# A change to a kernel

A Trainium2 kernel in raw Bass for eight cores. Each change is traced through the code before it is run; then its result is given, and at the end why.

## The inputs

From the reference program:

~~~python
D_MODEL = 1024
BATCH = 1
SEQ = 128
DEPTH = 1
DEC_BATCH = 1
DEC_SEQ = 1024
PAST_LEN = 128
GRID_W = 64
N_ATT_HEADS = 8
ATT_HEAD_DIM = 64
ATT_WIDTH = N_ATT_HEADS * ATT_HEAD_DIM
WIN_ROWS = 8
WIN_COLS = 16
N_ML_HEADS = 4
ML_HEAD_DIM = 128
ML_WIDTH = N_ML_HEADS * ML_HEAD_DIM
MIX_WIDTH = ATT_WIDTH + ML_WIDTH
N_GATES = 4 * N_ML_HEADS
PROJ_WIDTH = 3 * ATT_WIDTH + 4 * ML_WIDTH + N_GATES
ML_CHUNK = 64
D_FF = 2816
CONV_WIDTH = 3
ROPE_THETA = 10000.0
Q_BLOCK = 128
EPS = 1e-6
kernel_name = 'hybrid_natten_mlstm_prefix_dit_step'
_drawn_inputs = setup_inputs
def setup_inputs(seed: int = 0) -> dict:
    key = jax.random.key(seed)
    ks = jax.random.split(key, 26)
    f32 = jnp.float32
    def nrm(k, shape, s=1.0):
        return jax.random.normal(k, shape, f32) * s
    L = DEPTH
    i_bias = nrm(ks[0], (L, 2, 1, N_ML_HEADS), 0.1)
    f_bias = jnp.linspace(3.0, 6.0, N_ML_HEADS, dtype=f32) + nrm(ks[1], (L, 2, 1, N_ML_HEADS), 0.1)
    b_gate = jnp.concatenate([i_bias, f_bias], axis=2).reshape(L, N_GATES)
    return {
        'x_prompt': nrm(ks[2], (BATCH, SEQ, D_MODEL)),
        'x_sample': nrm(ks[3], (DEC_BATCH, DEC_SEQ, D_MODEL)),
        'cache_k': nrm(ks[4], (DEC_BATCH, L, PAST_LEN, N_ATT_HEADS, ATT_HEAD_DIM)),
        'cache_v': nrm(ks[5], (DEC_BATCH, L, PAST_LEN, N_ATT_HEADS, ATT_HEAD_DIM)),
        'state_C': nrm(ks[6], (DEC_BATCH, L, 2, N_ML_HEADS, ML_HEAD_DIM, ML_HEAD_DIM), 0.1),
        'state_n': nrm(ks[7], (DEC_BATCH, L, 2, N_ML_HEADS, ML_HEAD_DIM), 0.1),
        'state_m': nrm(ks[8], (DEC_BATCH, L, 2, N_ML_HEADS), 0.5),
        'c': nrm(ks[9], (DEC_BATCH, D_MODEL)),
        'c_ctx': nrm(ks[10], (D_MODEL,)),
        'w_mod': nrm(ks[11], (L, D_MODEL, 6 * D_MODEL), 0.5 * D_MODEL ** -0.5),
        'b_mod': nrm(ks[12], (L, 6 * D_MODEL), 0.02),
        'norm1_g': 1.0 + nrm(ks[13], (L, D_MODEL), 0.02),
        'norm2_g': 1.0 + nrm(ks[14], (L, D_MODEL), 0.02),
        'w_in': nrm(ks[15], (L, D_MODEL, PROJ_WIDTH), D_MODEL ** -0.5),
        'b_gate': b_gate,
        'q_norm_g': 1.0 + nrm(ks[16], (L, ATT_HEAD_DIM), 0.02),
        'k_norm_g': 1.0 + nrm(ks[17], (L, ATT_HEAD_DIM), 0.02),
        'rpb': nrm(ks[18], (L, N_ATT_HEADS, 2 * WIN_ROWS - 1, 2 * WIN_COLS - 1), 0.1),
        'ml_norm_g': 1.0 + nrm(ks[19], (L, ML_WIDTH), 0.02),
        'w_out': nrm(ks[20], (L, MIX_WIDTH, D_MODEL), MIX_WIDTH ** -0.5),
        'w_up': nrm(ks[21], (L, D_MODEL, 2 * D_FF), D_MODEL ** -0.5),
        'conv_w': nrm(ks[22], (L, CONV_WIDTH, 2 * D_FF), CONV_WIDTH ** -0.5),
        'conv_b': nrm(ks[23], (L, 2 * D_FF), 0.02),
        'w_down': nrm(ks[24], (L, D_FF, D_MODEL), D_FF ** -0.5),
    }
def setup_inputs(seed=0):
    import zlib
    import numpy as np
    out = dict(_drawn_inputs(seed))
    spreads = {}
    factors = {'cache_k': 4.542,
     'cache_v': 3.4,
     'state_C': 8.0,
     'state_n': 8.0,
     'state_m': 8.0,
     'norm2_g': 8.0,
     'q_norm_g': 8.0,
     'k_norm_g': 8.203,
     'rpb': 49.611,
     'ml_norm_g': 25.117,
     'conv_b': 8.0}
    for name, (base, spread) in spreads.items():
        noise = np.random.default_rng([zlib.crc32(name.encode()), seed]).standard_normal(out[name].shape)
        drawn = base * np.exp(spread * noise) if base else spread * noise
        out[name] = __import__('jax').numpy.asarray(drawn.astype(out[name].dtype))
    for name, factor in factors.items():
        out[name] = (out[name] * factor).astype(out[name].dtype)
    return out
~~~

## The kernel

This version passes the check below. Parts that the changes do not touch are left out, as marked.

~~~python
from contextlib import ExitStack
import concourse.bass as bass
from concourse import mybir
F32 = mybir.dt.float32
F32R = mybir.dt.float32r
ALU = mybir.AluOpType
ACT = mybir.ActivationFunctionType
AX = mybir.AxisListType
CORES = 8
P = 128
D = 1024
KT = D // P
CTX = 128
LAT = 1024
GRID_W = 64
GRID_H = LAT // GRID_W
WIN_ROWS, WIN_COLS = 8, 16
# ... lines 18 to 24 left out
FT = FF // P
EPS = 1e-6
NEG = -1e30
BLK = 512
# ... lines 29 to 33 left out
TOK = 8 * P
TT = TOK // P
# ... lines 36 to 42 left out
RB = 32
DIRS = ((0, 0), (1, RB))
FAR_RING = 4
SC1, SH1, G1, SC2, SH2, G2 = range(6)
# ... lines 47 to 53 stand in the diff
def stream_order():
    out, at = [], [0]
    def mod(*blocks):
        out.extend(("m", b, k) for k in range(KT) for b in blocks)
# ... lines 58 to 78 left out
STREAM = stream_order()
PLACE = {e: n for n, e in enumerate(STREAM)}
SPLITS = sum(1 for e in STREAM if e[0] == "w")
IN_AT = [GATE_N + IN_N * n for n in range(7)]
# ... lines 83 to 87 left out
    slot, before, last = [], [], {}
# ... lines 89 to 97 left out
def late_turn(i):
    return LATE_PAIRS.index(i - i % 2)
RAW_START = PLACE["m", 4, 0] // 2
RAW_END = (PLACE["w", OUT_AT + S_MIX] + R) // 2
RAW_PLACES = range(R // 2)
START_PLACES = range(R_END // 2, (R_END + R_START) // 2)
PAIR_SLOT, PAIR_BEFORE = pair_slots((len(STREAM) + 1) // 2, ((0, [*START_PLACES, *RAW_PLACES]), (RAW_START, RAW_PLACES), (RAW_END, range(R_END // 2))))
LATE_SLOT, LATE_BEFORE = pair_slots(len(LATE_PAIRS), ((0, range(S_MIX // 2)), (S_MIX // 2, range(S_END // 2))))
# ... lines 106 to 113 stand in the diff
    return sum(1 for j in range(i + 1) if which(j) == value)
class Links:
    def __init__(self, eng, sem):
        self.eng, self.sem, self.k = eng, sem, 0
# ... lines 118 to 121 left out
class Weights:
    def __init__(self, nc, ctx, io):
        self.io = io
        self.raw = ctx.enter_context(nc.sbuf_tensor("raw_slices", [P, R, BLK], F32))
        sem = lambda name: ctx.enter_context(nc.semaphore(name))
        self.raw_in = [sem(f"raw_in{j}") for j in range((R_END + R_START) // 2)]
        self.mod_used, self.mod_taken = sem("mod_used"), sem("mod_taken")
# ... lines 129 to 134 left out
    def early(self, nc, ctx):
        self.hi = ctx.enter_context(nc.sbuf_tensor("high_slices", [P, S, BLK], F32R))
        self.lo = ctx.enter_context(nc.sbuf_tensor("low_slices", [P, S, BLK], F32R))
# ... lines 138 to 143 left out
    def raw_at(self, place, n=1):
        at = 2 * PAIR_SLOT[place // 2] + place % 2
# ... lines 146 to 148 left out
        else:
            ring, at = (self.raw, at) if at < R else (self.raw_more, at - R)
        return ring[:, at:at + n, :] if n > 1 else ring[:, at, :]
    def late_pair(self, q):
        at = 2 * LATE_SLOT[q]
        (hi, lo), at = (self.late_parts[0], at) if at < S_MIX else (self.late_parts[1], at - S_MIX)
        return hi[:, at:at + 2, :], lo[:, at:at + 2, :]
    def parts(self, i, cols=slice(0, BLK)):
        if i < OUT_AT:
            return self.hi[:, i % S, cols], self.lo[:, i % S, cols]
        hi, lo = self.late_pair(late_turn(i))
        return hi[:, i % 2, cols], lo[:, i % 2, cols]
    def load(self, sp, until):
        while 2 * self.loaded < min(until, len(STREAM)):
            q = self.loaded
            before = PAIR_BEFORE[q]
            for e in [] if before is None else STREAM[2 * before:2 * before + 2]:
                if e[0] == "w" and whole(e[1]):
                    sp.wait_ge(self.released, e[1] + 1)
# ... lines 168 to 174 stand in the diff
            self.loaded += 1
    def wait_raw(self, eng, e):
        q = PLACE[e] // 2
        eng.wait_ge(self.raw_in[PAIR_SLOT[q]], 16 * PAIR_SLOT[:q + 1].count(PAIR_SLOT[q]))
        return self.raw_at(PLACE[e])
    def wait_low(self, eng, i):
        if i >= OUT_AT:
            eng.wait_ge(self.late_lo, late_turn(i) + 1)
        else:
            pool = early_on_pool(i)
            eng.wait_ge(self.lo_pool if pool else self.lo_dve, count(early_on_pool, i, pool))
    def act(self, act, slices):
        for i in slices:
            raw = self.wait_raw(act, ("w", i))
            if i >= S:
                act.wait_ge(self.released, i - S + 1)
            act.activation(self.parts(i)[0], raw, ACT.Copy).then_inc(self.hi_act, 1)
    def low(self, eng, i):
        eng.wait_ge(self.hi_act, i + 1)
        hi, lo = self.parts(i)
        return eng.tensor_tensor(lo, self.raw_at(PLACE["w", i]), hi.bitcast(F32), ALU.subtract)
# ... lines 196 to 203 left out
    def wait_late(self, eng, q):
        self.wait_raw(eng, ("w", LATE_PAIRS[q]))
        if LATE_BEFORE[q] is not None:
            eng.wait_ge(self.released, LATE_PAIRS[LATE_BEFORE[q]] + 2)
        return self.late_pair(q)[0], self.raw_at(PLACE["w", LATE_PAIRS[q]], 2)
    def late_act(self, act, pairs):
        for q in pairs:
            act.activation(*self.wait_late(act, q), ACT.Copy).then_inc(self.late_hi, 1)
    def late_low(self, eng, pairs):
        for q in pairs:
            eng.wait_ge(self.late_hi, q + 1)
            hi, lo = self.late_pair(q)
            eng.tensor_tensor(lo, self.raw_at(PLACE["w", LATE_PAIRS[q]], 2), hi.bitcast(F32), ALU.subtract).then_inc(self.late_lo, 1)
def pair(pe, out, a, b, first, last):
    n = out.shape[1] // 2
    low = lambda: pe.matmul(out[:, 0:n], a[1], b[:, 0, :], start=False, stop=False)
    if not first:
        low()
    mm = pe.matmul(out, a[0], b, start=first, stop=last)
    return low() if first else mm
def three(pe, out, a, b, first, last):
    pe.matmul(out, a[0], b[0], start=first, stop=False)
    pe.matmul(out, a[0], b[1], start=False, stop=False)
    return pe.matmul(out, a[1], b[0], start=False, stop=last)
def block_of(k):
    return range(IN_AT[k], IN_AT[k] + IN_N)
COLS = {}
for _name, _n in (("c", KT), ("b_mod", 6 * KT), ("gains", 2 * KT), ("b_gate", 1), ("qk_gain", 2), ("ml_gain", MH), ("m_init", 1),
                  ("flag", 1), ("edge", 1), ("conv_w", 3 * 2 * FT), ("conv_b", 2 * FT)):
    COLS[_name] = slice(sum(s.stop - s.start for s in COLS.values()), sum(s.stop - s.start for s in COLS.values()) + _n)
N_COLS = COLS["conv_b"].stop
MATS = {}
for _name, _n in (("ident", P), ("swap", P), ("pairs", P), ("cos_q", OWN), ("sin_q", OWN)):
    MATS[_name] = slice(sum(s.stop - s.start for s in MATS.values()), sum(s.stop - s.start for s in MATS.values()) + _n)
N_MATS = MATS["sin_q"].stop
def project(nc, io, keep, w, right):
    with ExitStack() as ctx, ExitStack() as far:
        def sb(name, shape, dt=F32):
            return ctx.enter_context(nc.sbuf_tensor(name, shape, dt))
        def ps(name, n):
            return ctx.enter_context(nc.psum_tensor(name, [P, n], F32))
        def sem(name):
            return ctx.enter_context(nc.semaphore(name))
        cols, mats, modc = keep["cols"], keep["mats"], keep["mod"]
        w.early(nc, ctx)
        space = right.enter_context(nc.sbuf_tensor("tokens", [P, TT * (MW + MH * HD)], F32, side="right"))
        xT = space[:, 0:KT * TOK].rearrange("p (k n) -> p k n", k=KT)
        keep["k_ml"] = k_ml = space[:, 0:TT * MW].rearrange("p (t n) -> p t n", t=TT)
        keep["v_ml"] = v_ml = space[:, TT * MW:].rearrange("p (t h n) -> p t h n", t=TT, h=MH)
        h_far = far.enter_context(nc.sbuf_tensor("pj_h_far", [P, KT, 2, FAR], F32R, side="right"))
        far.close()
        keep["kT"] = kT = right.enter_context(nc.sbuf_tensor("keysT", [P, HP, KEYS], F32, side="right"))
        keep["v_at"] = v_at = right.enter_context(nc.sbuf_tensor("values", [P, AT, AW], F32, side="right"))
# ... lines 257 to 269 left out
        lf, li, run, row_tmp = (scratch[0:RW, j * TOK:(j + 1) * TOK] for j in range(4))
        gain = sb("pj_gain", [P, KT])
        csilu = keep["csilu"]
        acc = [sb(f"pj_mod_acc{j}", [P, BLK]) for j in range(2)]
# ... lines 274 to 280 stand in the diff
        res = sb("pj_own_result", [RW, 3, OWN])
        nat = keep["qT"][0:RW, :, :, :].rearrange("p a h n -> p (a h n)")[:, 0:6 * P].rearrange("p (a n) -> p a n", a=3)
        tiny = sb("pj_tiny", [RW, 8])
        two = ps("pj_two", 2 * BLK)
        rows = ps("pj_rows", 2 * BLK)
        unit = [ps(f"pj_unit{j}", BLK) for j in range(3)]
        spare = ps("pj_spare", BLK)
# ... lines 288 to 298 left out
        far_summed = sem("pj_far_summed")
        far_rstd = sem("pj_far_rstd")
        far_scaled = sem("pj_far_scaled")
# ... lines 302 to 308 stand in the diff
        h_hi = sem("pj_h_hi")
        far_shifted = sem("pj_far_shifted")
        h_lo_near = sem("pj_h_lo_near")
# ... lines 312 to 341 left out
        act_link = sem("pj_act_link")
# ... lines 343 to 345 left out
        KV_BANKS = 5
        ones, ident = keep["ones"], mats[:, MATS["ident"]]
        def near_or_far(k, t):
            if t < NT:
                return [h_near[:, k, part, t * P:(t + 1) * P] for part in range(2)]
            return [h_far[:, k, part, t * P - NEAR:(t + 1) * P - NEAR] for part in range(2)]
        @block.sync
        def _(sp):
            def load_x(j, tokens, done):
                sp.dma_start(xT[:, 2 * j:2 * j + 2, tokens], io["xT"][:, 2 * j:2 * j + 2, tokens]).then_inc(done[j], 16)
            for j in range(4):
                load_x(j, slice(0, NEAR), near_in)
            w.load(sp, PLACE["m", 4, 0])
            for j in range(4):
                load_x(j, slice(NEAR, TOK), far_in)
            w.load(sp, PLACE["m", 10, 0] + R)
        @block.gpsimd
        def _(pool):
            link = Links(pool, pool_link)
            w.pool(pool, range(GATE_N + KT))
            pool.wait_ge(w.released, IN_AT[MK] + KT)
# ... lines 367 to 373 left out
        def wait_kv(eng, b, t):
            if t == TT - 1:
                eng.wait_ge(w.released, IN_AT[b] + KT)
            else:
                eng.wait_ge(kv_done, (TT - 1) * (b - MV) + t + 1)
# ... lines 379 to 386 stand in the diff
            a = [rows[:, 0:BLK], rows[:, BLK:], unit[0][:, :], spare[:, :]] if b == MO else [two[:, 0:BLK], two[:, BLK:], unit[1][:, :], unit[2][:, :]]
            return [x[:, 0:2 * OWN] for x in a]
        def rms_cuts():
            n = 2 * OWN
            return [(slice(0, n), unit[0][:, 0:n]), (slice(n, 2 * n), spare[:, 0:n])]
        def token_bank(t):
            return (rows[:, 0:BLK], rows[:, BLK:], two[:, BLK:])[t % 3]
        def wait_tile(eng, b, t, done):
            if t == NT - 1:
                eng.wait_ge(w.released, IN_AT[b] + KT)
            else:
# ... lines 398 to 421 stand in the diff
                pe.wait_ge(added, j + 1)
# ... lines 423 to 430 stand in the diff
                return three(pe, out, w.parts(i, at), (h[:, k, 0, tokens], h[:, k, 1, tokens]), first, last)
            def gates_near(ks):
                for k in ks:
                    if k % 4 == 0:
                        w.wait_low(pe, k // 4)
                    pe.wait_ge(h_lo_near, k + 1)
                    gate_product(rows[:, 0:BLK], slice(0, BLK), k, h_near, k == 0, k == KT - 1)
                    gate_product(rows[:, BLK:NEAR], slice(BLK, NEAR), k, h_near, k == 0, False)
            def gates_far():
                for k in range(KT):
                    pe.wait_ge(h_lo_far, k + 1)
                    mm = gate_product(rows[:, NEAR:TOK], slice(0, FAR), k, h_far, False, k == KT - 1)
                    if k % 4 == 3:
                        mm.then_inc(w.released, 1)
            def sum_far():
                pe.wait_ge(far_added, KT - 1)
                pe.wait_ge(mod_read, 4)
                pe.matmul(spare[:, P:P + FAR], ones[:, :], far_sum, start=True, stop=True).then_inc(far_summed, 1)
            def token_tile(b, t, bank, last, ks=range(KT)):
                for k in ks:
                    if t == 0:
                        w.wait_low(pe, IN_AT[b] + k)
                    mm = three(pe, bank, near_or_far(k, t), w.parts(IN_AT[b] + k), k == 0, k == KT - 1)
                    if last:
                        mm.then_inc(w.released, 1)
                return mm
            def kv_block(b, first=0, between=lambda t: None):
                for t in range(first, TT):
                    n = TT * (b - MV) + t
                    if n >= KV_BANKS:
                        pe.wait_ge(kv_read, n - KV_BANKS + 1)
                    mm = token_tile(b, t, kv_bank(n), t == TT - 1)
                    if t < TT - 1:
                        mm.then_inc(kv_done, 1)
                    between(t)
            def own_block(b):
                for k in range(KT):
                    w.wait_low(pe, IN_AT[b] + k)
                    for c, bank in enumerate(own_banks(b)):
                        at = slice(c * P, c * P + P)
                        mm = pair(pe, bank, w.parts(IN_AT[b] + k, at), h_near[:, k, :, 0:OWN], k == 0, k == KT - 1)
# ... lines 472 to 477 left out
            def ak_turn(t):
                pe.wait_ge(ak_scaled, t + 1)
                if t >= 2:
                    pe.wait_ge(ak_read, t - 1)
# ... lines 482 to 505 stand in the diff
                pe.wait_ge(weigh, 1)
                pe.wait_ge(own_rows, 1)
                for t in range(1, TT):
                    pe.transpose(rows[:, (t - 1) * RW:t * RW], run[:, t * P:(t + 1) * P], ident[0:RW, 0:RW])
                for t in range(2):
# ... lines 511 to 517 stand in the diff
                    turn_weights()
            kv_block(MK, 0, beside_keys)
            pe.wait_ge(kv_read, 2 * TT - 1)
            own_block(MQ)
            pe.wait_ge(kv_read, 2 * TT)
            pe.wait_ge(turned_read, 1)
            pe.wait_ge(mod_read, 8)
# ... lines 525 to 533 left out
            for t in range(NT):
                wait_bank(t)
                mm = token_tile(AK, t, token_bank(t), t == NT - 1)
# ... lines 537 to 546 left out
            for t in range(NT):
                wait_bank(NT + t)
                mm = token_tile(AV, t, token_bank(NT + t), t == NT - 1)
# ... lines 550 to 553 left out
                if t == 1:
                    mod_columns(8)
                if t == NT - 1:
                    mod_columns(9)
        @block.scalar
        def _(act):
# ... lines 560 to 562 left out
            act.activation(csilu[:, :], cols[:, COLS["c"]], ACT.Silu).then_inc(silu_c, 1)
            for k in range(KT):
                act.wait_ge(near_in[k // 2], 16)
                if k >= 2:
                    act.wait_ge(added, k // 2)
                act.activation(sq[k % 2], xT[:, k, 0:NEAR], ACT.Square).then_inc(squared, 1)
# ... lines 569 to 576 stand in the diff
                act.wait_ge(hi_done, k + 1)
                act.activation(xT[:, k, tokens], xT[:, k, tokens], ACT.Identity, **at).then_inc(done, 1)
            def near(k):
                act.wait_ge(scaled, k + 1)
                act.wait_ge(gained, k // (KT // 2) + 1)
                set_h(k, slice(0, NEAR), h_near, h_hi, h_set)
# ... lines 583 to 594 left out
            for to, name in ((mats[:, :], "mats"), (cos[:, :, :, :], "cos"), (sin[:, :, :, :], "sin"), (keep["pick"][:, :, :], "pick")):
# ... lines 596 to 608 left out
            link.wait(act.activation(rstd[:, NEAR:], spare[:, P:P + FAR], ACT.Ln, scale=1.0 / D, bias=keep["eps"][:, 0:1]))
            act.activation(rstd[:, NEAR:], rstd[:, NEAR:], ACT.Exp, scale=-0.5).then_inc(far_rstd, 1)
            for k in range(KT):
                act.wait_ge(far_scaled, k + 1)
                set_h(k, slice(NEAR, TOK), h_far, far_hi, far_shifted)
            for to, name in ((li, "mask_i"), (lf, "mask_f")):
                act.dma_start(to, io[name]).then_inc(small_in, 16)
            def take_v(t):
                n = t
                wait_kv(act, MV, t)
                act.wait_ge(ones_set, 2)
                act.activation(v_ml[:, t, :, 0:MD], kv_bank(n).rearrange("p (h n) -> p h n", h=MH), ACT.Copy).then_inc(kv_read, 1)
            def take_k(t):
                n = TT + t
# ... lines 623 to 625 left out
                act.activation(k_raw[t % 2], kv_bank(n), ACT.Copy, scale=MD ** -0.5).then_inc(kv_read, 1)
# ... lines 627 to 629 left out
            link.wait(act.activation(row_tmp, row_tmp, ACT.Exp, scale=-1.0))
# ... lines 631 to 633 left out
            for t in range(4, TT - 1):
                take_v(t)
            w.act(act, block_of(MK))
            take_v(TT - 1)
# ... lines 638 to 642 left out
            act.activation(keep["rows"][:, 0:OWN], nat[:, 1, 0:OWN], ACT.Copy, scale=-1.0).then_inc(own_exp, 1)
            act.activation(keep["rows"][:, OWN:2 * OWN], nat[:, 1, 0:OWN], ACT.Exp, scale=-1.0, bias=tiny[:, 4:5]).then_inc(own_exp, 1)
            act.activation(keep["rows"][:, 2 * OWN:3 * OWN], nat[:, 2, 0:OWN], ACT.Exp, scale=-1.0).then_inc(own_exp, 1)
            for t in range(TT - 1):
                take_k(t)
            w.act(act, block_of(MQ))
            take_k(TT - 1)
            w.act(act, block_of(MO))
            act.wait_ge(w.released, IN_AT[MQ] + KT)
            for c, bank in enumerate(own_banks(MQ)):
                act.activation(keep["q_ml"][:, c, :], bank[:, 0:OWN], ACT.Copy).then_inc(own_read, 1)
            w.act(act, block_of(AQ))
            act.wait_ge(w.released, IN_AT[MO] + KT)
            for c, bank in enumerate(own_banks(MO)):
                act.activation(keep["o_gate"][:, c, :], bank[:, 0:OWN], ACT.Copy).then_inc(own_read, 1)
            w.act(act, block_of(AK))
            act.wait_ge(w.released, IN_AT[AQ] + KT)
            act.wait_ge(k_rope, TT)
            for c, bank in enumerate(own_banks(AQ)):
                act.activation(q_raw[:, c * OWN:(c + 1) * OWN], bank[:, 0:OWN], ACT.Copy).then_inc(own_read, 1)
# ... lines 663 to 669 left out
            def take_ak(t):
                act.wait_ge(ak_turned, t + 1)
                act.activation(kT[:, :, t * P:(t + 1) * P], unit[1 + t % 2][:, :].rearrange("p (h n) -> p h n", h=HP), ACT.Identity,
                               scale=cols[:, COLS["qk_gain"]][:, 1:2]).then_inc(ak_read, 1)
            def take_av(t):
                wait_tile(act, AV, t, av_done)
                act.activation(v_at[:, t, :], token_bank(NT + t), ACT.Copy).then_inc(av_read, 1)
# ... lines 677 to 680 left out
            for at, bank in rms_cuts():
                op = act.activation(rms_r[:, at], bank, ACT.Ln, scale=1.0 / AD, bias=keep["eps"][:, 0:1])
            link.wait(op)
            act.activation(rms_r, rms_r, ACT.Exp, scale=-0.5).then_inc(rms_rstd, 1)
# ... lines 685 to 695 left out
        def _(dve):
# ... lines 697 to 699 left out
            dve.memset(ones[:, :], 1.0).then_inc(ones_set, 1)
            dve.memset(nat[:, :, :], 0.0)
            dve.memset(keep["qT"][AD:P, 0, :, :], 0.0)
            dve.wait_ge(silu_c, 1)
            def mod_block(b, ks=range(KT)):
# ... lines 705 to 711 stand in the diff
                        dve.tensor_scalar(to, raw, csilu[:, 0:1], None, ALU.mult).then_inc(w.mod_used, 1)
                    else:
                        dve.wait_ge(w.mod_used, turn * KT + k)
                        dve.scalar_tensor_tensor(out=to, in0=raw, scalar=csilu[:, k:k + 1], in1=to, op0=ALU.mult, op1=ALU.add).then_inc(w.mod_used, 1)
            for j in range(KT // 2):
                dve.wait_ge(squared, 2 * j + 2)
                if j >= 2:
# ... lines 719 to 725 stand in the diff
                dve.tensor_tensor(xT[:, k, 0:NEAR], xT[:, k, 0:NEAR], rstd[:, 0:NEAR], ALU.mult).then_inc(scaled, 1)
            def scale_far(k):
                dve.tensor_tensor(xT[:, k, NEAR:], xT[:, k, NEAR:], rstd[:, NEAR:], ALU.mult).then_inc(far_scaled, 1)
            def low_near(k):
                dve.wait_ge(h_set, k + 1)
                dve.tensor_tensor(h_near[:, k, 1, :], xT[:, k, 0:NEAR], h_near[:, k, 0, :].bitcast(F32), ALU.subtract).then_inc(h_lo_near, 1)
# ... lines 732 to 734 left out
            def add_far(ks):
                for k in ks:
# ... lines 737 to 740 left out
            def gain_of(part):
                mod_take(2 * part, 2 * part + 1)
                dve.wait_ge(mod_read, 2 * part + 2)
                at = slice(part * KT // 2, (part + 1) * KT // 2)
# ... lines 745 to 759 stand in the diff
            low_near(1)
            mod_block(2, range(1, 3))
            low_near(2)
            mod_block(2, range(3, 5))
# ... lines 764 to 770 stand in the diff
            low_near(5)
            add_far(range(4, 6))
# ... lines 773 to 779 stand in the diff
                scale_far(k)
                low_far(k - 1)
            low_far(KT - 1)
# ... lines 783 to 789 stand in the diff
            dve.scalar_tensor_tensor(out=li[:, :], in0=rows[0:RW, :], scalar=bias[0:RW], in1=li[:, :], op0=ALU.add, op1=ALU.add)
            link.wait(dve.tensor_scalar(run[:, :], rows[64:64 + RW, :], bias[64:64 + RW], None, ALU.add))
            dve.scalar_tensor_tensor(out=row_tmp, in0=run[:, :], scalar=-1.0, in1=run[:, :], op0=ALU.mult, op1=ALU.max).then_inc(soft_in, 1)
            mod_block(5, range(4))
# ... lines 794 to 821 left out
            mod_block(5, range(4, KT))
            def rope(t):
                dve.wait_ge(kv_read, TT + t + 1)
# ... lines 825 to 829 left out
                c = cos[:, t:t + 1, :, :].to_broadcast([P, MH, 2, 32])
# ... lines 831 to 841 left out
            mod_block(6)
# ... lines 843 to 845 left out
            dve.tensor_copy(keep["w_cols"][:, :, :], rows[:, 0:(TT + 1) * RW].rearrange("p (t r) -> p t r", r=RW)).then_inc(turned_read, 1)
            dve.memset(keep["qT"][0:AD, 1, :, :], 0.0)
            mod_take(5)
            mod_block(7)
# ... lines 850 to 856 left out
            def add_own(b, to):
                for c, bank in enumerate(own_banks(b)):
                    dve.wait_ge(own_read, (MQ, MO, AQ).index(b) * 4 + c + 1)
# ... lines 860 to 889 left out
            mod_block(8, range(4))
            sum_ak(1)
            scale_ak(1)
            mod_block(8, range(4, KT))
# ... lines 894 to 896 left out
            for b in range(2):
                at = slice(AD * b, AD * b + AD)
# ... lines 899 to 905 left out
            mod_block(9)
# ... lines 907 to 909 left out
def mix(nc, io, keep, w):
    with ExitStack() as ctx:
        def sb(name, shape, dt=F32):
            return ctx.enter_context(nc.sbuf_tensor(name, shape, dt))
        def sem(name):
            return ctx.enter_context(nc.semaphore(name))
        cols, mats, ones, pick = keep["cols"], keep["mats"], keep["ones"], keep["pick"]
# ... lines 917 to 925 left out
        kw = [sb(f"mx_kw{j}", [P, TT - 1, MD]) for j in range(2)]
# ... lines 927 to 936 left out
        acc = keep["mod_acc"] = [keep[name][:, :, :].rearrange("p h n -> p (h n)")[:, 0:BLK] for name in ("q_ml", "o_gate")]
# ... lines 938 to 960 left out
        both = sem("mx_both")
# ... lines 962 to 984 left out
        def row(n):
# ... lines 986 to 991 left out
        def _(sp):
            def load_bias(n):
                if n >= 3:
                    sp.wait_ge(biased, n - 2)
                for rows in (slice(0, QT // 16 * 16), slice(QT // 16 * 16, QT)):
                    sp.dma_start(bias[n % 3][rows, :], io["bias"][n][rows, :]).then_inc(bias_in[n % 3], 16)
            sp.dma_start(causal[:, :, :, :], io["causal"]).then_inc(causal_in, 16)
            sp.dma_start(state[:, :, :, :], io["start"]).then_inc(start_in, 16)
            for n in range(3):
                load_bias(n)
            sp.dma_start(io["new_k"], kT[:, :, 0:OWN]).then_inc(outs, 16)
            sp.dma_start(io["new_v"], v_at[:, 0:2, :]).then_inc(outs, 16)
            sp.dma_start(io["new_m"], keep["m_out"][:, :]).then_inc(outs, 16)
            ahead = PLACE["m", MOD_BLOCKS - 2, 0] + R
            w.load(sp, ahead // 2 * 2)
            sp.wait_ge(state_done, N)
            sp.dma_start(io["new_state"], state[:, :, :, :]).then_inc(outs, 16)
            for n in range(UNITS):
                if n + 3 < UNITS:
                    load_bias(n + 3)
                w.load(sp, (ahead + sum(m < n for m in MOD_AT)) // 2 * 2)
            w.load(sp, (ahead + 2 * KT) // 2 * 2)
            sp.wait_ge(outs, 64)
        @block.gpsimd
        def _(pool):
            for n in range(N):
                if n >= 2:
                    pool.wait_ge(upd_done, n - 1)
                h, r = n // 2, row(n)
                pool.tensor_tensor(kw[n % 2][:, :, :], k_ml[:, 1:TT, h * MD:(h + 1) * MD],
                                   w_cols[:, 0:TT - 1, r:r + 1].to_broadcast([P, TT - 1, MD]), ALU.mult).then_inc(kw_done, 1)
        @block.tensor
        def _(pe):
# ... lines 1025 to 1028 left out
            def update(n):
# ... lines 1030 to 1032 left out
                for t in range(1, TT):
                    mm = pe.matmul(one[n % 2][:, 0:HD], kw[n % 2][:, t - 1, :], v_ml[:, t, n // 2, :], start=(t == 1), stop=(t == TT - 1))
# ... lines 1035 to 1041 left out
            def read_out(n):
# ... lines 1043 to 1049 left out
                for part, (v, c) in enumerate((([v_ml[:, t, h, 0:MD] for t in range(2)], state[:, r, h, 0:MD]), ([ones[:, :]] * 2, n_rep[n % 2][:, :]))):
                    o = out[:, part * OWN:(part + 1) * OWN]
# ... lines 1052 to 1095 left out
            def head_sums(c):
# ... lines 1097 to 1099 left out
                pe.matmul(one[3][:, 0:2 * OWN], ones[:, :], hsq[:, 2 * c:2 * c + 2, :].rearrange("p h n -> p (h n)"), start=True, stop=True).then_inc(h_sum, 1)
# ... lines 1101 to 1126 left out
        def _(act):
            link = Links(act, act_link)
            def spread(n):
# ... lines 1130 to 1132 left out
                act.activation(bc[n % 3][:, :], bank(0, n, NR), ACT.Copy).then_inc(bc_read, 1)
# ... lines 1134 to 1136 left out
            def spread_n(n):
# ... lines 1138 to 1140 left out
                act.activation(n_rep[n % 2][:, :], ones[:, :], ACT.Identity, scale=state[:, n % 2, n // 2, MD:HD]).then_inc(n_done, 1)
            for t in range(2):
                act.wait_ge(turned, t + 1)
                act.activation(k_own[:, :, t, :], one[2 + t][:, :].rearrange("p (h n) -> p h n", h=MH), ACT.Copy).then_inc(turned_read, 1)
# ... lines 1145 to 1150 left out
            def exps(n):
                act.wait_ge(biased, n + 1)
                p = prob[n % 3][0:QT, :]
                act.activation(p, p, ACT.Exp, scale=-1.0, bias=low[0:QT, n:n + 1], accum_out=total[0:QT, n:n + 1]).then_inc(expd, 1)
            def take_probs(n):
# ... lines 1156 to 1158 left out
                act.activation(probT[n % 2], one[n % 2][:, 0:AT * QT].rearrange("p (t n) -> p t n", t=AT), ACT.Copy).then_inc(taken, 1)
            def take_head(n):
                act.wait_ge(summed, n + 1)
                act.wait_ge(inverted, n + 1)
                act.activation(heads[0:QT, n % 2, n // 2 * AD:(n // 2 + 1) * AD], one[2 + n % 2][0:QT, 0:AD], ACT.Identity, scale=total[0:QT, n:n + 1])\
                   .then_inc(heads_taken, 1)
            for n in range(UNITS + 4):
# ... lines 1166 to 1171 left out
                if n in PRE_TURNS:
                    w.late_act(act, [PRE_TURNS.index(n)])
# ... lines 1174 to 1176 left out
                if n == GATED - 2:
                    act.wait_ge(h_sum_read, 2)
                    link.wait(act.activation(den[:, 0, :, :], den[:, 0, :, :], ACT.Ln, scale=1.0 / MD, bias=keep["eps"][:, 0:1]))
                    act.activation(den[:, 0, :, :], den[:, 0, :, :], ACT.Exp, scale=-0.5).then_inc(h_rstd, 1)
                if n == GATED + 1:
                    act.wait_ge(h_out, 1)
                    act.activation(mixed[:, HP:, 0, :], num[:, 1, :, :], ACT.Copy).then_inc(ml_hi, 1)
        @block.vector
        def _(dve):
            link = Links(dve, vec_link)
            dve.wait_ge(causal_in, 16)
            def log_weights(n):
# ... lines 1189 to 1191 left out
                for t in range(2):
                    a = w_cols[:, TT - 1 + t, row(n):row(n) + 1]
# ... lines 1194 to 1234 left out
            def mod_slice(j):
                b, k = MOD_BLOCKS - 2 + j // KT, j % KT
                raw = w.wait_raw(dve, ("m", b, k))
                a = acc[j // KT]
                if j == KT:
                    dve.wait_ge(h_out, 1)
                if k == 0:
                    op = dve.tensor_scalar(a, raw, keep["csilu"][:, 0:1], None, ALU.mult)
                else:
                    dve.wait_ge(w.mod_used, mod_turn(b) * KT + k)
                    op = dve.scalar_tensor_tensor(out=a, in0=raw, scalar=keep["csilu"][:, k:k + 1], in1=a, op0=ALU.mult, op1=ALU.add)
                op.then_inc(w.mod_used, 1)
# ... lines 1247 to 1257 left out
            for n in range(UNITS + 4):
# ... lines 1259 to 1266 left out
                if n in MOD_AT:
                    mod_slice(MOD_AT.index(n))
                if n - 1 in PRE_TURNS:
                    w.late_low(dve, [PRE_TURNS.index(n - 1)])
# ... lines 1271 to 1284 left out
def finish(nc, io, keep, w):
    with w.more, ExitStack() as ctx:
        def sb(name, shape, dt=F32):
            return ctx.enter_context(nc.sbuf_tensor(name, shape, dt))
        def sem(name):
            return ctx.enter_context(nc.semaphore(name))
# ... lines 1291 to 1345 left out
        def _(sp):
            sp.dma_start(xo[:, :, :], io["x_own"]).then_inc(x_in, 16)
            w.load(sp, len(STREAM))
            for first, end in ((0, 4), (4, 7), (7, KT)):
                sp.wait_ge(y_done, end)
                sp.dma_start(io["y"][:, first:end, :], y[:, first:end, :]).then_inc(y_out, 16)
            sp.wait_ge(y_out, 48)
# ... lines 1353 to 1360 left out
        def _(pe):
            def rank(out, i, c, x, first, last):
                at = slice(c * P, c * P + P)
                return pair(pe, out[:, c, 0:2 * OWN], w.parts(i, at), x, first, last)
# ... lines 1365 to 1368 left out
            def by_columns(out, slices, xs, first, done):
                for c in range(4):
                    for n, i in enumerate(slices):
                        if c == 0:
                            w.wait_low(pe, i)
                        mm = rank(out, i, c, xs(n), first and n == 0, n == len(slices) - 1)
# ... lines 1375 to 1386 left out
            for k in range(KT):
                pe.wait_ge(squared, k + 1)
                mm = pe.matmul(banks[0][:, 0, 0:OWN], keep["ones"][:, :], sq[:, k, :], start=(k == 0), stop=(k == KT - 1))
            mm.then_inc(summed, 1)
            for j in range(KT):
                mm = pe.matmul(banks[1][:, 0, j:j + 1], keep["mod_acc"][j // 4][:, j % 4 * P:(j % 4 + 1) * P], keep["ones"][:, 0:1], start=True, stop=True)
            mm.then_inc(g2_out, 1)
            for b in range(U):
# ... lines 1395 to 1398 left out
                for k in range(KT):
# ... lines 1400 to 1402 left out
                    if whole(i):
                        raw = w.wait_raw(pe, ("w", i))
                        for c in range(4):
                            mm = pe.matmul(banks[b % 2][:, c, 0:OWN], raw[:, c * P:(c + 1) * P], h2_whole[:, WHOLE.index(k), :], start=False, stop=(k == KT - 1))
# ... lines 1407 to 1411 left out
            for d in range(2):
                pe.wait_ge(u_done, U - 1 + d)
                rest = FT - KT if d else FT
                for f in range(rest):
# ... lines 1416 to 1422 left out
            by_columns(banks[(U + 1) % 2], range(SPLITS - KT, SPLITS), lambda n: g[:, rest + n, :, :], False, y_cols)
        @block.scalar
        def _(act):
# ... lines 1426 to 1429 left out
            for half in range(2):
                act.wait_ge(heads_turned, half + 1)
                act.activation(mixed[:, 0:HP, 0, half * QT:(half + 1) * QT], turned_bank(half), ACT.Copy).then_inc(heads_hi, 1)
# ... lines 1433 to 1439 left out
            link.wait(act.activation(rstd[:, :], banks[0][:, 0, 0:OWN], ACT.Ln, scale=1.0 / D, bias=keep["eps"][:, 0:1]))
            act.activation(rstd[:, :], rstd[:, :], ACT.Exp, scale=-0.5).then_inc(rstd_done, 1)
            for k in range(KT):
# ... lines 1443 to 1445 left out
                if k in WHOLE:
                    act.activation(h2_whole[:, WHOLE.index(k), :], xn[:, k, :], ACT.Identity, bias=modc[:, m:m + 1]).then_inc(h2_set, 1)
            w.late_act(act, EARLY[6:])
            def take_lows(b):
# ... lines 1450 to 1452 left out
                act.activation(lows[b % 2][:, :, :], banks[b % 2][:, :, OWN:2 * OWN], ACT.Copy).then_inc(lows_read, 1)
            def centre(b):
# ... lines 1455 to 1457 left out
                for c in range(4):
# ... lines 1459 to 1461 left out
                    act.activation(conv[b % 2][:, c, :], u[b % 2][:, c, :], ACT.Identity, scale=cols[:, tap:tap + 1], bias=cols[:, off:off + 1])\
# ... lines 1463 to 1466 left out
            def high_g(b):
                act.wait_ge(g_done, b + 1)
                act.activation(g[:, 2 * b:2 * b + 2, 0, :], gx[b % 2][:, :, :], ACT.Copy).then_inc(g_hi, 1)
# ... lines 1470 to 1482 left out
        def _(dve):
            link = Links(dve, vec_link)
            def gated(out, tiles, acc, gate, done, x):
                for part in range(2):
                    for j in tiles:
                        m = mod_at(gate, j)
                        op = dve.scalar_tensor_tensor(out=out[:, j, :], in0=acc[:, j % 4, part * OWN:(part + 1) * OWN], scalar=modc[:, m:m + 1],
                                                      in1=(out if part else x)[:, j, :], op0=ALU.mult, op1=ALU.add)
                        if part:
                            op.then_inc(done, 1)
                    if not part:
                        link.wait(op)
            def gated_by_columns(out, acc, gate, done, x, cols_done, end, beside=lambda k: None):
                for c in range(4):
                    dve.wait_ge(*((cols_done, c + 1) if c < 3 else (w.released, end)))
                    gated(out, [4 + c], acc, gate, done, x)
# ... lines 1499 to 1501 left out
            for half in range(2):
                at = slice(half * QT, (half + 1) * QT)
# ... lines 1504 to 1513 left out
            def low_h2(k):
# ... lines 1515 to 1518 left out
                if k in WHOLE:
                    dve.wait_ge(h2_set, WHOLE.index(k) + 1)
                    pad = h2_whole[:, WHOLE.index(k), CTX_AT - 1:CTX_AT]
# ... lines 1522 to 1531 left out
            at = slice(G2 * KT, (G2 + 1) * KT)
# ... lines 1533 to 1572 left out
def token_lists(core):
# ... lines 1574 to 1576 left out
    lo, hi = LAT, 0
    for q in range(a, e):
# ... lines 1579 to 1581 left out
        lo, hi = min(lo, rs * GRID_W + cs), max(hi, (rs + WIN_ROWS - 1) * GRID_W + cs + WIN_COLS)
    lo, hi = min(lo, a), max(hi, e)
    assert hi - lo <= NEAR
    more = NEAR - (hi - lo)
    lo, more = lo - min(more, lo), more - min(more, lo)
    hi += more
    before, after = np.arange(a - 1, -1, -1), np.arange(e, LAT)
    nb, na = a - lo, hi - e
    return np.concatenate([np.arange(a, e), before[:nb], after[:na], before[nb:], after[na:]])
def core_constants(core):
# ... lines 1592 to 1594 left out
    cos, sin = np.ones((TOK, 2, 32), f), np.zeros((TOK, 2, 32), f)
    at = np.arange(TOK)
    if core < LATENT_CORES:
# ... lines 1598 to 1601 left out
        for g, p in enumerate((tokens // GRID_W, tokens % GRID_W)):
            ang = p.astype(f)[:, None] * freq[None, :]
            cos[:, g], sin[:, g] = np.cos(ang), np.sin(ang)
# ... lines 1605 to 1610 left out
    tile = lambda x: x.reshape(TT, P, 2, 32).transpose(1, 0, 2, 3)
# ... lines 1612 to 1635 left out
        at = np.nonzero((kr >= rs) & (kr < rs + WIN_ROWS) & (kc >= cs) & (kc < cs + WIN_COLS))
# ... lines 1637 to 1641 left out
def lay_out(inp):
# ... lines 1643 to 1648 left out
    part = lambda n: w_mod[:, n * D:(n + 1) * D]
# ... lines 1650 to 1656 left out
    for place, first in ((0, 0), (RB, 2 * MH), (64, MH), (64 + RB, 3 * MH)):
# ... lines 1658 to 1678 left out
    for core in range(CORES):
# ... lines 1680 to 1695 left out
def program(nc, io):
    with ExitStack() as ctx, ExitStack() as right:
        keep = {}
        def keeping(name, shape, dt=F32, to=ctx):
            keep[name] = to.enter_context(nc.sbuf_tensor("keep_" + name, shape, dt))
# ... lines 1701 to 1744 left out
~~~

## The check

Each version is built for the chip and then run in the instruction-level simulator with its race detector on. The run must end, and the outputs must be finite and agree with the reference within bounds. A version can fail by a data race, a semaphore race, a deadlock, NaN or inf, wrong values, a read of memory that it has not written, or a refusal by the build. The simulator fills memory that was never written with NaN and refuses most reads of bytes that still belong to an earlier tile. The race detector takes semaphore waits and drains, with what follows from them, as order. Queue order serves between TensorE's matmuls and transposes, except in the row-tile case below; on another engine it does not order a compute instruction's write after an earlier compute instruction's read, whatever the distance. It also counts as data races, when nothing orders them, two engines on one PSUM bank and 32-partition quadrant, reads included; two matmuls from different row tiles of one tiling mode into one bank and quadrant; and two Pool instructions in which different Q7 cores both read or both write the same 16 partitions, the cores being counted from each operand's start partition. A wait on an engine's compute instruction covers its earlier compute instructions. Most reads of SBUF or PSUM bytes last written under another tensor's name are refused, padding included.

## Change 1, to the kernel above

~~~diff
--- before.py
+++ after.py
@@ -47,7 +47,7 @@
 MOD_BLOCKS = 6 * D // BLK
 GATE_N, IN_N, UP_BLOCKS, DOWN_N = 2, KT, 2 * FF // BLK, FT
 MV, MK, MQ, MO, AQ, AK, AV = range(7)
-MOD_ON_TENSOR = (1,)
+MOD_ON_TENSOR = (0, 1, 3, 4)
 S, S_MIX, S_END = 10, 10, 14
 R, R_END, R_START = 12, 26, 12
 WHOLE = (KT - 2, KT - 1)
@@ -106,8 +106,9 @@
 def mod_at(part, k):
     return k // 4 * 2 * 4 + part * 4 + k % 4 if part in (SC1, SH1) else part * KT + k
 MOD_ON_VECTOR = [b for b in range(MOD_BLOCKS) if b not in MOD_ON_TENSOR]
+TENSOR_MODS = [e[1:] for e in STREAM if e[0] == "m" and e[1] in MOD_ON_TENSOR]
 def mod_turn(b):
-    return (MOD_ON_TENSOR if b in MOD_ON_TENSOR else MOD_ON_VECTOR).index(b)
+    return MOD_ON_VECTOR.index(b)
 def early_on_pool(i):
     return i % 2 == 1 and i < GATE_N + KT
 def count(which, i, value=True):
@@ -168,7 +169,7 @@
                 elif e[0] == "w":
                     self.wait_low(sp, e[1])
                 elif e[1] in MOD_ON_TENSOR:
-                    sp.wait_ge(self.mod_taken, mod_turn(e[1]) * KT + e[2] + 1)
+                    sp.wait_ge(self.mod_taken, TENSOR_MODS.index(e[1:]) + 1)
                 else:
                     sp.wait_ge(self.mod_used, mod_turn(e[1]) * KT + e[2] + 1)
             sp.dma_start(self.raw_at(2 * q, 2), self.io["stream"][:, 2 * q:2 * q + 2, :]).then_inc(self.raw_in[PAIR_SLOT[q]], 16)
@@ -274,7 +275,6 @@
         q_gain = sb("pj_q_gain", [P, 1])
         cos = sb("pj_cos", [P, TT, 2, 32])
         sin = sb("pj_sin", [P, TT, 2, 32])
-        mod_row_at = cos[0:1, :, :, :].rearrange("p t g f -> p (t g f)")
         half = sb("pj_half", [P, AH])
         ak_sum = sb("pj_ak_sum", [P, NT, AH])
         own = keep["q_ml"][0:RW, 0:2, :]
@@ -302,7 +302,6 @@
         far_hi = sem("pj_far_hi")
         gained = sem("pj_gained")
         h_set = sem("pj_h_set")
-        mod_row = sem("pj_mod_row")
         cols_done = sem("pj_cols_done")
         mod_read = sem("pj_mod_read")
         scaled = sem("pj_scaled")
@@ -379,8 +378,6 @@
         def mod_out(blocks):
             at = slice(4 * blocks[0], 4 * blocks[-1] + 4)
             return (spare if blocks[0] < 8 else two)[:, at], at
-        def mod_row_bank(b):
-            return unit[0][0:1, :]
         def kv_bank(n):
             return (unit[0][:, :], unit[1][:, :], unit[2][:, :], two[:, 0:BLK], two[:, BLK:])[n % KV_BANKS]
         def own_banks(b):
@@ -398,24 +395,21 @@
                 eng.wait_ge(done, t + 1)
         @block.tensor
         def _(pe):
-            def mod_slices(b, ks):
+            def mod_direct(blocks, ks=range(KT)):
                 for k in ks:
-                    raw = w.wait_raw(pe, ("m", b, k))
-                    pe.matmul(mod_row_bank(b), csilu[:, k:k + 1], raw, start=(k == 0), stop=(k == KT - 1)).then_inc(w.mod_taken, 1)
-            def mod_columns(*blocks):
-                if blocks[0]:
-                    pe.wait_ge(mod_read, blocks[0])
-                if blocks[-1] in MOD_ON_TENSOR:
-                    pe.wait_ge(mod_row, mod_turn(blocks[-1]) + 1)
-                for b in blocks:
-                    if b not in MOD_ON_TENSOR:
-                        pe.wait_ge(w.mod_used, (mod_turn(b) + 1) * KT)
-                    row = b in MOD_ON_TENSOR
-                    for j in range(4):
-                        at = slice(j * P, (j + 1) * P)
-                        part = mod_row_at[:, at] if row else acc[mod_turn(b) % 2][:, at]
-                        mm = pe.matmul(mod_out((b,))[0][:, j:j + 1], part, ones[0:1 if row else P, 0:1], start=True, stop=True)
-                    mm.then_inc(cols_done, 1)
+                    for b in blocks:
+                        raw = w.wait_raw(pe, ("m", b, k))
+                        for j in range(4):
+                            mm = pe.matmul(mod_out((b,))[0][:, j:j + 1], raw[:, j * P:(j + 1) * P], csilu[:, k:k + 1],
+                                           start=(k == 0 and j == 0 and b == blocks[0]), stop=(k == KT - 1 and j == 3 and b == blocks[-1]))
+                        mm.then_inc(w.mod_taken, 1)
+            def mod_columns(b):
+                pe.wait_ge(w.mod_used, (mod_turn(b) + 1) * KT)
+                pe.wait_ge(mod_read, b // 4 * 4 if b < 4 else b)
+                for j in range(4):
+                    part = acc[mod_turn(b) % 2][:, j * P:(j + 1) * P]
+                    mm = pe.matmul(mod_out((b,))[0][:, j:j + 1], part, ones[:, 0:1], start=True, stop=True)
+                mm.then_inc(cols_done, 1)
             pe.wait_ge(ones_set, 1)
             pe.wait_ge(silu_c, 1)
             for j in range(KT // 2):
@@ -423,8 +417,7 @@
                 for at in (slice(0, BLK), slice(BLK, NEAR)):
                     mm = pe.matmul(two[:, at], ones[:, :], sq_sum[j % 2][:, at], start=(j == 0), stop=(j == KT // 2 - 1))
                 mm.then_inc(summed, 1)
-            mod_slices(1, range(KT))
-            mod_columns(0, 1)
+            mod_direct((0, 1))
             def gate_product(out, tokens, k, h, first, last):
                 i = k // 4
                 at = slice(k % 4 * P, k % 4 * P + P)
@@ -482,24 +475,31 @@
                 for hp in range(HP):
                     mm = pe.transpose(unit[1 + t % 2][:, hp * P:(hp + 1) * P], ak_norm[t % 2][:, hp * P:(hp + 1) * P], ident)
                 mm.then_inc(ak_turned, 1)
-            first, rest = range(KT // 2), range(KT // 2, KT)
-            for k in first:
+            def v_chunk(k):
+                pe.wait_ge(h_hi, k + 1)
+                w.wait_low(pe, IN_AT[MV] + k)
+                hi, lo = w.parts(IN_AT[MV] + k)
+                for t in range(KV_BANKS):
+                    for part in (hi, lo):
+                        pe.matmul(kv_bank(t), near_or_far(k, t)[0], part, start=(k == 0 and part is hi), stop=False)
                 pe.wait_ge(h_lo_near, k + 1)
                 for t in range(KV_BANKS):
-                    token_tile(MV, t, kv_bank(t), False, [k])
-                if k < 2:
-                    gates_near([k])
-            mod_columns(2, 3)
-            gates_near([2, 3])
-            for k in rest:
-                pe.wait_ge(h_lo_near, k + 1)
-                for t in range(KV_BANKS):
-                    mm = token_tile(MV, t, kv_bank(t), False, [k])
+                    mm = pe.matmul(kv_bank(t), near_or_far(k, t)[1], hi, start=False, stop=(k == KT - 1))
                     if k == KT - 1:
                         mm.then_inc(kv_done, 1)
-                if k == KT // 2 + 1:
+            for k in range(KT // 2):
+                v_chunk(k)
+            gates_near([0, 1])
+            mod_direct((3,))
+            mod_columns(2)
+            gates_near([2, 3])
+            for k in range(KT // 2, KT):
+                v_chunk(k)
+                if k == KT - 2:
                     sum_far()
                 gates_near([k])
+            pe.wait_ge(far_rstd, 1)
+            mod_direct((4,))
             gates_far()
             kv_block(MV, KV_BANKS)
             def turn_weights():
@@ -511,7 +511,7 @@
                     mm = pe.transpose(rows[:, (TT - 1 + t) * RW:(TT + t) * RW], nat[:, 0, t * P:(t + 1) * P], ident[0:RW, 0:RW])
                 mm.then_inc(turned, 1)
             def beside_keys(t):
-                for b, at in ((4, 1), (5, 4), (6, 5), (7, TT - 1)):
+                for b, at in ((5, 4), (6, 5), (7, TT - 1)):
                     if t == at:
                         mod_columns(b)
                 if t == 3:
@@ -569,8 +569,6 @@
             act.wait_ge(summed, KT // 2)
             link.wait(act.activation(rstd[:, 0:NEAR], two[:, 0:NEAR], ACT.Ln, scale=1.0 / D, bias=keep["eps"][:, 0:1]))
             act.activation(rstd[:, 0:NEAR], rstd[:, 0:NEAR], ACT.Exp, scale=-0.5).then_inc(rstd_done, 1)
-            act.wait_ge(w.mod_taken, KT)
-            act.activation(mod_row_at, mod_row_bank(1), ACT.Copy).then_inc(mod_row, 1)
             def set_h(k, tokens, hi, hi_done, done):
                 at = dict(scale=gain[:, k:k + 1], bias=modc[:, mod_at(SH1, k):mod_at(SH1, k) + 1])
                 act.activation(hi[:, k, 0, :], xT[:, k, tokens], ACT.Identity, **at).then_inc(hi_done, 1)
@@ -705,7 +703,7 @@
                 turn = mod_turn(b)
                 to = acc[turn % 2][:, :]
                 if turn >= 2 and ks[0] == 0:
-                    dve.wait_ge(cols_done, MOD_ON_VECTOR[turn - 2] + 1)
+                    dve.wait_ge(cols_done, turn - 1)
                 for k in ks:
                     raw = w.wait_raw(dve, ("m", b, k))
                     if k == 0:
@@ -719,7 +717,11 @@
                     dve.wait_ge(summed, j - 1)
                 dve.tensor_tensor(sq_sum[j % 2], sq[0], sq[1], ALU.add).then_inc(added, 1)
             def mod_take(*blocks):
-                dve.wait_ge(cols_done, blocks[-1] + 1)
+                for b in blocks:
+                    if b in MOD_ON_TENSOR:
+                        dve.wait_ge(w.mod_taken, TENSOR_MODS.index((b, KT - 1)) + 1)
+                    else:
+                        dve.wait_ge(cols_done, mod_turn(b) + 1)
                 bank, at = mod_out(blocks)
                 dve.tensor_tensor(modc[:, at], bank, cols[:, COLS["b_mod"]][:, at], ALU.add).then_inc(mod_read, len(blocks))
             def scale(k):
@@ -745,15 +747,11 @@
                 sc1 = mod_at(SC1, at.start)
                 dve.scalar_tensor_tensor(out=gain[:, at], in0=modc[:, sc1:sc1 + KT // 2], scalar=1.0, in1=cols[:, COLS["gains"]][:, at],
                                          op0=ALU.add, op1=ALU.mult).then_inc(gained, 1)
-            mod_block(0, range(3))
             dve.wait_ge(rstd_done, 1)
-            for k in range(3, KT):
-                scale(k - 3)
-                mod_block(0, [k])
-            for k in range(KT - 3, KT):
+            for k in range(KT):
                 scale(k)
+            gain_of(0)
             w.dve(dve, range(3))
-            gain_of(0)
             low_near(0)
             w.dve(dve, range(3, 6))
             mod_block(2, range(1))
@@ -764,7 +762,6 @@
             low_near(3)
             mod_block(2, range(5, KT))
             w.dve(dve, range(GATE_N + KT // 2, GATE_N + KT))
-            mod_block(3)
             gain_of(1)
             low_near(4)
             add_far(range(1, 4))
@@ -773,7 +770,6 @@
             low_near(6)
             add_far(range(6, KT))
             low_near(7)
-            mod_block(4, range(4))
             dve.wait_ge(far_rstd, 1)
             scale_far(0)
             for k in range(1, KT):
@@ -783,7 +779,6 @@
             dve.wait_ge(h_lo_near, KT)
             dve.wait_ge(h_lo_far, KT)
             dve.memset(v_ml[:, :, :, MD:HD], 1.0).then_inc(ones_set, 1)
-            mod_block(4, range(4, KT))
             dve.wait_ge(small_in, SMALL)
             dve.wait_ge(w.released, GATE_N)
             bias = cols[:, COLS["b_gate"]]
~~~

### Trace

1. The hunks in order.
   - `MOD_ON_TENSOR` grows from (1,) to (0, 1, 3, 4).
   - `TENSOR_MODS` lists tensor slices in stream order; `mod_turn` serves vector blocks only.
   - The loader's `mod_taken` threshold follows that list.
   - `mod_row_at`, `mod_row` and `mod_row_bank` go (cos, unit[0]).
   - `mod_slices` becomes `mod_direct` into spare; `mod_columns` takes one block.
   - The first PE call becomes `mod_direct((0, 1))`.
   - The V loop becomes `v_chunk`; `sum_far` moves to k = 6; blocks 3 and 4 go direct.
   - `beside_keys` drops block 4.
   - ACT drops its row copy.
   - DVE: new `cols_done` thresholds, new `mod_take` waits, `scale` in one loop, `mod_block` 0, 3 and 4 removed.

2. Arithmetic of `mod_direct`. The stationary operand is `raw[:, j*P:(j+1)*P]`, [128,128] F32; the moving operand is `csilu[:, k:k+1]`, [128,1]. The output is one column of 128, summed over partitions and, by accumulation, over k = 0..7. The old path was sum over k on DVE, then a matmul with ones. The result is the same vector in the same column. SBUF operands and a PSUM output are legal, and `mod_columns` already has one-column outputs.

3. Does one `start` for eight interleaved columns work? For (0, 1), k=0, b=0, j=0 starts at spare column 0. The Trainium skill's PSUM page says a starting matmul clears the written-bits of the whole bank on its quadrants, and a later one overwrites where a bit is clear and adds where it is set. Columns 1 to 7 at k=0 therefore overwrite, and k = 1..7 add. No other start on spare falls inside, as PE runs only this loop. Block 3 starts at column 12 with no open group beside it. `mod_columns(2)` follows with starts on columns 8..11, which clear bits but not block 3's finished data. Block 4 uses 16..19 alone. Every sum is closed before the next start.

4. Counts of `mod_taken`. PE order is (0,k),(1,k) for k = 0..7, giving 16, then block 3 to 24, then block 4 to 32. The generator `("m", b, k) for k in range(KT) for b in blocks` has that nesting. The calls to `mod` in `stream_order` are left out. If 0 and 1 share a call and 3 precedes 4, thresholds agree: `index((1, 7)) + 1` = 16, `index((3, 7)) + 1` = 24, block 4 = 32. Nothing printed contradicts this.

5. Vector counts. MOD_ON_VECTOR is 2,5,6,7,8,9,10,11, turns 0 to 7. `mod_columns(2)` waits `mod_used` 8, block 5 waits 16. The accumulator reuse wait is `turn - 1`: block 6 (turn 2) waits `cols_done` 1, block 2's column matmuls, which last read acc[0]. Block 7 waits 2, block 5. `mod_take(5)` waits 2. In mix, block 10 is turn 6; `mod_used` stands at 48 after 2,5,6,7,8,9, and `mod_turn(b) * KT + k` = 48 + k. The counts agree.

6. Does PE write spare while DVE reads blocks 0 and 1? `mod_direct((3,))` has no `mod_read` wait, and `mod_columns(2)` waits only 0. Before it, `v_chunk(3)` waits `h_lo_near` 4, incremented by `low_near(3)`, which DVE issues after `gain_of(0)` and its read of spare. A wait on a DVE compute instruction covers earlier ones, so the bank is free. Blocks 2 and 3 are read after `mod_taken` 24 and `cols_done` 1; the next PE write to spare, `sum_far`, waits `mod_read` 4. ACT's Ln reads spare, then Exp raises `far_rstd`, awaited before block 4. Block 5 then waits `mod_read` 5. The take of block 4 is in left-out lines, but it must raise `mod_read` to 5 for the existing count of 8, and it goes through the new `mod_take`.

7. `v_chunk` data. It waits `h_hi` k+1 before the hi tokens; `set_h` raises that on the activation writing `h_near[:, k, 0, :]`. `wait_low` covers the weight's lo, which itself follows hi. Tokens' lo comes after `h_lo_near` k+1. The products are hi·hi, hi·lo, lo·hi, as in `three`. Start is at k=0 on the first; stop and `kv_done` at k=7 on the last, five increments as before. Could `two` (banks 3 and 4) still be under ACT's Ln with only `h_hi` awaited? `near` activations come after `rstd_done`, through `scaled`, so the Ln has finished. unit[0] no longer has an ACT reader.

8. Deadlock around gains. DVE's `gain_of(0)` needs `mod_taken` 16; PE reaches that after the sums, needing only the first 16 slices, and 24 raw slots are open at the start. DVE then reaches `low_near(3)` after five slices of block 2; PE meanwhile runs chunks 0..3 needing slices 2..5, split by `w.dve(dve, range(3, 6))` and Pool. Next PE takes block 3 and columns of block 2, while DVE completes block 2 and slices 6 and 8 (Pool takes 7 and 9), then `gain_of(1)`. Are block 3's slices a blockage in the ring? At low_near(3), DVE has asked only for block 2 up to k=4; if 2 and 3 alternate, that is ten slices, and with ten W slices still under 24. No cycle appears.

9. The far chain. `sum_far` at k=6 needs `far_added` 7, whose last part `add_far(range(6, KT))` follows `low_near(6)`. `v_chunk(6)` itself needs `low_near(6)` and nothing later, so moving it from 5 to 6 adds no new prerequisite for ACT's Ln. PE then runs gates 6, chunk 7 (`low_near(7)`, ahead of DVE's wait on `far_rstd`), and waits `far_rstd`. `gates_far` needed that anyway. Block 4's raw slices are released there; the slices still needed before it are those of V, which no printed line places behind block 4.

10. Raw slots reused. Some START storage is freed at m(4,0). Block 3's raw is now read by PE. A later overwrite by far tokens follows `far_scaled`, which DVE issues after its `mod_taken` 24 wait; so PE's reads are ordered through DVE. The exact storage is in left-out lines.

11. Removed parts. `mod_row` had ACT as only printed incrementer and `mod_columns` as only waiter; both go. cos keeps its DMA load. A left-out ACT wait on `cols_done` would now see smaller counts, but none is printed. DVE's `rstd_done` wait still precedes every `scale`, and `rstd_done` follows the squares. A `mod_read` wait of 0 is harmless.

12. Gates. `gates_near([0, 1])` waits for slice 0's lo at k=0; k=4 waits slice 1. Starts occur at k=0 in each rows bank; `gates_far` continues in the second one. Direct blocks touch spare only.

13. Weighed: the riskiest new access is block 3's write to spare without its own wait, closed by `pe.wait_ge(h_lo_near, k + 1)` at k=3. Next is the stream order behind `TENSOR_MODS`, left out but consistent with the printed nesting. No printed line yields a fault, so the forecast is a pass.

Verdict before the run: it passes the check (chance of passing: 82 in 100).

### Result

The version passed the check. It also gave the right result on a Trainium2 chip.

## Why change 1 passed

A near version failed with a data race:

~~~text
PsumBankConflict: PSUM bank conflict (core 0): PE WRITE(pj_spare) and the earlier Activation READ(pj_spare) both use PSUM bank 7, partitions 0-31, and nothing orders them: the earlier instruction is Activation instruction #51 and engine PE is only synchronized with Activation instructions through #50.
Prior Instruction I-1675 : ACT Activation wait:S[pj_far_summed]>=1 out=[dt.float32@pj_scratch_set+3200:[[4096, 128], [1, 384]]] in=[dt.float32@pj_spare_set+128:[[512, 128], [1, 384]], dt.float32@keep_eps_set:[[1, 128], [1, 1]], 0.0009765625, 0] func=ActivationFunctionType.Ln  update:S[pj_act_link]++1
[cut]
~~~

From that version to this one:

~~~diff
--- before.py
+++ after.py
@@ -499,4 +499,5 @@
                     sum_far()
                 gates_near([k])
+            pe.wait_ge(far_rstd, 1)
             mod_direct((4,))
             gates_far()
~~~

The place most likely to break is PSUM bank 7, the bank of `spare`. `sum_far()` writes the far sums there, ACT reads them with the `ACT.Ln` on `spare[:, P:P + FAR]`, and this change then makes PE write the same bank again in `mod_direct((4,))`. `mod_direct` waits only for its raw slices, through `w.wait_raw`, so nothing in it follows that read.

`pe.wait_ge(far_rstd, 1)` keeps it right. `far_rstd` is raised by the `ACT.Exp` that ACT issues after the Ln, and by the check's own statement a wait on an engine's compute instruction covers its earlier compute instructions.

The near version differs by that one line. Its message names a PE write to `pj_spare` and Activation instruction #51, an Ln waiting on `pj_far_summed`, with PE synchronized only through #50. The columns differ, but the PSUM page counts a conflict per bank and 32-partition quadrant, reads included, and the message reports bank 7, partitions 0-31.

In the kernel before the change, block 4 went through `mod_columns(4)` inside `kv_block(MK, 0, beside_keys)`. That came after `gates_far()`, whose `h_lo_far` waits likely carried the same order by way of `far_scaled` and `far_rstd`; the `h_lo_far` increment is left out.

The trace in hindsight. The forecast was right. Step 6 decided it: "ACT's Ln reads spare, then Exp raises `far_rstd`, awaited before block 4." Step 13 ranks block 3's write riskiest; the near run broke at block 4's.

Step 9 is incomplete in "gates 6, chunk 7 (`low_near(7)`, ahead of DVE's wait on `far_rstd`), and waits `far_rstd`": `gates_near([7])` runs between chunk 7 and the wait. Step 11 is loosely worded in "`mod_row` had ACT as only printed incrementer and `mod_columns` as only waiter; both go": `mod_columns` stays, only its wait goes.

Three smaller statements are false. Step 2's "The old path was sum over k on DVE, then a matmul with ones" does not hold for block 1, which `mod_slices` already summed over k on PE into a row. Step 7's "unit[0] no longer has an ACT reader" holds only for the row copy ahead of the V products: `take_v` still reads `unit[0]` through `kv_bank(0)`, and `rms_cuts` gives it to a later Ln. Step 8 splits the low parts of slices 2..5 between `w.dve(dve, range(3, 6))` and Pool, but slice 2 is outside that range and `early_on_pool` gives Pool only odd slices; the range that holds it is `w.dve(dve, range(3))`. None of the three changes the forecast.

Steps 4, 6, 8, 9 and 10 leaned on left-out lines: stream order, block 4's take, raw storage. The simulator result settles these for that run; the chip result was right as well.

To carry over. When a change gives TensorE a new write into a PSUM bank that another engine reads, even at other columns, check for a wait on that read, or on a later compute instruction of its engine, directly or by way of another engine, before the first new matmul.
